# A change to a kernel

A Trainium2 kernel in Tile for eight cores. Each change is traced through the code before it is run; then its result is given, and at the end why.

## The inputs

From the reference program:

~~~python
D_MODEL = 1024
BATCH = 1
SEQ = 512
DEPTH = 2
GRID_W = 64
CTX_LEN = 256
EPS = 1e-6
FOURIER_HEADS = 4
FOURIER_HEAD_DIM = D_MODEL // 8
FOURIER_WIDTH = FOURIER_HEADS * FOURIER_HEAD_DIM
HEAD_DIM = 64
N_Q_HEADS = (D_MODEL // 2) // HEAD_DIM
N_KV_HEADS = 2
GQA_GROUP = N_Q_HEADS // N_KV_HEADS
ATTN_WIDTH = N_Q_HEADS * HEAD_DIM
KV_WIDTH = N_KV_HEADS * HEAD_DIM
Q_END = FOURIER_WIDTH + ATTN_WIDTH
IN_WIDTH = Q_END + 2 * KV_WIDTH
MIX_WIDTH = FOURIER_WIDTH + ATTN_WIDTH
WINDOW = 128
BLOCK = 128
ROPE_THETA = 10000.0
POOL_WINDOWS = (2, 4, 8, 16)
POOL_GROUP = D_MODEL // len(POOL_WINDOWS)
FFN_HIDDEN = ((-(-8 * D_MODEL // 3)) + 255) // 256 * 256
N_EVEN = (DEPTH + 1) // 2
N_ODD = DEPTH // 2
kernel_name = "hybrid_fourier_window_pool_dit"
_drawn_inputs = setup_float32
def setup_float32(seed: int = 0) -> dict:
    key = jax.random.key(0)
    ks = jax.random.split(key, 18)
    f32 = jnp.float32
    def nrm(k, shape, s=1.0):
        return s * jax.random.normal(k, shape, f32)
    return {
        'x': nrm(ks[0], (BATCH, SEQ, D_MODEL)),
        'c': nrm(ks[1], (BATCH, D_MODEL)),
        'ctx': nrm(ks[2], (BATCH, CTX_LEN, D_MODEL)),
        'c_ctx': nrm(ks[3], (D_MODEL,)),
        'ada_w': nrm(ks[4], (DEPTH, D_MODEL, 6 * D_MODEL), 0.5 * D_MODEL ** -0.5),
        'ada_b': nrm(ks[5], (DEPTH, 6 * D_MODEL), 0.02),
        'norm_mix_g': 1.0 + nrm(ks[6], (DEPTH, D_MODEL), 0.05),
        'norm_ffn_g': 1.0 + nrm(ks[7], (DEPTH, D_MODEL), 0.05),
        'mix_in_w': nrm(ks[8], (N_EVEN, D_MODEL, IN_WIDTH), D_MODEL ** -0.5),
        'mix_out_w': nrm(ks[9], (N_EVEN, MIX_WIDTH, D_MODEL), MIX_WIDTH ** -0.5),
        'attn_sink': nrm(ks[10], (N_EVEN, N_Q_HEADS), 0.5),
        'pool_w': nrm(ks[11], (N_ODD, len(POOL_WINDOWS), POOL_GROUP, POOL_GROUP), POOL_GROUP ** -0.5),
        'pool_scale': 1.0 + nrm(ks[12], (N_ODD, D_MODEL), 0.1),
        'ffn_w1': nrm(ks[13], (DEPTH, D_MODEL, FFN_HIDDEN), D_MODEL ** -0.5),
        'ffn_w3': nrm(ks[14], (DEPTH, D_MODEL, FFN_HIDDEN), D_MODEL ** -0.5),
        'ffn_w2': nrm(ks[15], (DEPTH, FFN_HIDDEN, D_MODEL), FFN_HIDDEN ** -0.5),
        'final_g': 1.0 + nrm(ks[16], (D_MODEL,), 0.05),
    }
def setup_float32(seed=0):
    import zlib
    import numpy as np
    out = dict(_drawn_inputs(seed))
    spreads = {}
    factors = {'ctx': 3.798, 'norm_mix_g': 3.625, 'norm_ffn_g': 2.669, 'attn_sink': 8.0}
    for name, (base, spread) in spreads.items():
        noise = np.random.default_rng([zlib.crc32(name.encode()), seed]).standard_normal(out[name].shape)
        drawn = base * np.exp(spread * noise) if base else spread * noise
        out[name] = __import__('jax').numpy.asarray(drawn.astype(out[name].dtype))
    for name, factor in factors.items():
        out[name] = (out[name] * factor).astype(out[name].dtype)
    return out
def setup_inputs():
    return {k: jnp.asarray(v).astype(jnp.bfloat16) for k, v in setup_float32(0).items()}
~~~

## The kernel

This version passes the check below. Parts that the changes do not touch are left out, as marked.

~~~python
import numpy as np
import ml_dtypes
import concourse.bass as bass
from concourse import mybir
ALL = ("core_a", "core_b", "hbm")
BF = mybir.dt.bfloat16
F32 = mybir.dt.float32
H16 = mybir.dt.float16
AF = mybir.ActivationFunctionType
OP = mybir.AluOpType
GROUPS = [list(range(8))]
EPS = 1e-6
MT = [(0, 128), (128, 128), (256, 96)]
SHARE = {"og0": "wout", "og1": "wout2", "rc20": "xt", "rc21": "ada2", "ob00": "dft", "ob01": "xT",
         "hg10": "hg00", "hg11": "hg01", "ob10": "dft", "ob11": "xT", "rc30": "xt", "rc31": "ada2", "gT10": "gT00", "gT11": "gT01",
         "wps": "cT", "wp": "ct", "B1bc": "ada1", "xh0": "qT", "xh1": "kT", "s00": "r1", "s01": "r2", "s10": "kcn", "s11": "ub",
         "zz0": "wkc", "zz1": "wvc", "of0": "qn", "of1": "zc"}
CH = [dict(n0=31, n0p=32, t0=0, n1=30, n1p=32, a=-8, st=30, w=46), dict(n0=33, n0p=33, t0=248, n1=34, n1p=34, a=232, st=34, w=50)]
def input_shard_spec():
    return {
        "ffn_w1": (None, None, ALL),
        "ffn_w3": (None, None, ALL),
        "ffn_w2": (None, ALL, None),
    }
def _bf(a):
    return np.ascontiguousarray(np.asarray(a, dtype=np.float64).astype(np.float32).astype(ml_dtypes.bfloat16))
def _hf(a):
    return np.ascontiguousarray(np.asarray(a, dtype=np.float64).astype(np.float16))
def _tables():
# ... lines 30 to 44 left out
    R = np.zeros((64, 64))
# ... lines 46 to 53 left out
    ident = np.eye(128)
# ... lines 55 to 73 left out
def kernel(tc, ins, outs):
    nc = tc.nc
    out = outs[0]
    T = {k: nc.inline_tensor(v, name="tab_" + k) for k, v in _tables().items()}
    V, A, G, PE, S = nc.vector, nc.scalar, nc.gpsimd, nc.tensor, nc.sync
    sb = tc.sbuf_pool(name="sb", bufs=1)
    with sb as sb, tc.sbuf_pool(name="wk", bufs=2) as wk, tc.manual_schedule():
        def T_(shape, dt, name):
            return sb.tile(shape, dt, name=name, tag=SHARE.get(name, name))
        hist = []
        depth = [5]
        def after(inst, name):
            tc.add_manual_dep(inst, name, mybir.DependencyInfo(mybir.DependencyClass.Sync, mybir.DependencyReason.DATA), reason="order")
        def ld(o, i):
            d = S.dma_start(out=o, in_=i)
            if len(hist) >= depth[0]:
                after(d.ins, hist[-depth[0]].name)
            hist.append(d.ins)
            return d
        rows1 = T_([16, 128], BF, "rows1")
        A.dma_start(out=rows1[0:8, :], in_=ins["c"][0, :].rearrange("(k p) -> k p", p=128))
        A.dma_start(out=rows1[8:16, :], in_=ins["c_ctx"][:].rearrange("(k p) -> k p", p=128))
        ident = T_([128, 128], BF, "ident")
        A.dma_start(out=ident[:], in_=T["ident"][:, :])
# ... lines 98 to 101 left out
        ones = T_([128, 128], BF, "ones")
# ... lines 103 to 106 left out
        A.activation(out=tset[:, 2:3], in_=ones[:, 0:1], func=AF.Silu)
# ... lines 108 to 156 left out
        w1, w3, w2 = [], [], []
        def load_w2(l, c):
            for m, (o, n) in enumerate(MT):
                ld(c[0:n, m, :], ins["ffn_w2"][l, o:o + n, :])
# ... lines 161 to 190 left out
        onesg = T_([128, 128], BF, "onesg")
# ... lines 192 to 194 left out
        epst = T_([1, 2, 64], BF, "epst")
# ... lines 196 to 203 left out
        sqf = [T_([128, 8, 64], BF, f"sqf{z}") for z in range(2)]
# ... lines 205 to 209 left out
        def rstd(dst, x, fill=(), raw=False):
            fill = list(fill)
            shp = list(dst.shape)
            ya = wk.tile([128, 50], F32, name="nwa", tag="nwa")
            yb = wk.tile([128, 50], F32, name="nwb", tag="nwb")
            y, t = (q[0:shp[0], 0:shp[1]] for q in (ya, yb))
            def f():
                if fill:
                    fill.pop(0)()
            if raw:
                xe = wk.tile([128, 50], F32, name="nwx", tag="nwx")
                xs = xe[0:shp[0], 0:shp[1]]
                V.tensor_scalar(out=xs, in0=x, scalar1=1.0 / 1024, scalar2=EPS, op0=OP.mult, op1=OP.add)
                f()
                x = xs
            V.tensor_scalar(out=y.bitcast(mybir.dt.int32), in0=x.bitcast(mybir.dt.int32), scalar1=-0.5, scalar2=1594946424.6, op0=OP.mult, op1=OP.add)
            f()
            V.tensor_tensor(out=t, in0=y, in1=y, op=OP.mult)
            f()
            V.tensor_tensor(out=t, in0=t, in1=x, op=OP.mult)
            f()
            V.scalar_tensor_tensor(out=t, in0=t, scalar=-2.253378666136723, in1=t, op0=OP.add, op1=OP.mult)
            f()
            V.scalar_tensor_tensor(out=dst, in0=t, scalar=2.282568482986885, in1=y, op0=OP.add, op1=OP.mult)
            while fill:
                f()
        def win_ap(t, off, st, n, w):
            return bass.AP(t.tensor, t.offset + off * t.ap[-1][0], [list(t.ap[0]), [st * t.ap[-1][0], n], [t.ap[-1][0], w]])
        with tc.psum_pool(name="ps", bufs=8) as pp:
            def P(name):
                return pp.tile([128, 512], F32, name=name, tag="ps")
            junkp = pp.tile([128, 512], F32, name="wj", tag="ps")
            def warm(n):
                for _ in range(n):
                    PE.matmul(junkp[:], lhsT=ones[:], rhs=wz[:], start=True, stop=True)
# ... lines 245 to 256 left out
            flip = [0]
            def copy(dst, src, eng=None):
                flip[0] ^= 1
                if eng is V or (eng is None and flip[0]):
                    V.tensor_copy(out=dst, in_=src)
                else:
                    A.copy(out=dst, in_=src)
            def stat6(i, eng):
                src = xt[:, i, :] if i < 4 else ct[:, i - 4, :]
                junk = wk.tile([128, 1024], BF, name="junk", tag=f"junk{i % 2}", bufs=1)
                if eng is A:
                    A.activation(out=junk[:], in_=src, func=AF.Square, accum_out=ss[:, i:i + 1])
                else:
                    V.scalar_tensor_tensor(out=junk[:], in0=src, scalar=1.0, in1=src, op0=OP.mult, op1=OP.mult,
                                           accum_out=ss[:, i:i + 1])
            def xtrans(half, engs):
                for j in range(0, 8, 2):
                    p = P("xT")
                    for jj in range(2):
                        for i in range(2):
                            PE.matmul(p[:, jj * 256 + i * 128:jj * 256 + (i + 1) * 128],
                                      lhsT=xt[:, half * 2 + i, (j + jj) * 128:(j + jj + 1) * 128],
                                      rhs=ident[:], start=True, stop=True)
                    copy(xT[:, j:j + 2, half * 256:(half + 1) * 256], p[:].rearrange("p (a b) -> p a b", a=2), engs[j // 2])
            def ctrans():
                for j in range(0, 8, 2):
                    p = P("cT")
                    for jj in range(2):
                        for i in range(2):
                            PE.matmul(p[:, jj * 256 + i * 128:jj * 256 + (i + 1) * 128],
                                      lhsT=ct[:, i, (j + jj) * 128:(j + jj + 1) * 128],
                                      rhs=ident[:], start=True, stop=True)
                    copy(cT[:, j:j + 2, :], p[:].rearrange("p (a b) -> p a b", a=2), A)
            def ada(w, nm, two, name, P=P, eng=V, blk=None):
                n = 2 if two else 1
                p = P("ada")
# ... lines 293 to 339 left out
            G.tensor_tensor(out=wvc[:], in0=wuv[:, :, 128:192], in1=A1[:, 1, :].unsqueeze(2).to_broadcast([128, 8, 64]), op=OP.mult)
            G.tensor_tensor(out=wuA[:, 5:8, :], in0=wuv[:, 5:8, :], in1=A1[:, 0, 5:8].unsqueeze(2).to_broadcast([128, 3, 192]), op=OP.mult)
            xtrans(1, (A, A, A, A))
            rstd(rr[:, 0:4], ss[:, 0:4], [lambda k=k: V.tensor_scalar(out=wqA[:, k, :], in0=wqk[:, k, :], scalar1=A1[:, 0, k:k + 1], scalar2=None, op0=OP.mult) for k in range(8)], True)
            pqk = P("qk")
            def qk(hh):
                for k in range(8):
                    PE.matmul(pqk[:, hh * 256:(hh + 1) * 256], lhsT=wqA[:, k, :], rhs=xT[:, k, hh * 256:(hh + 1) * 256], start=(k == 0), stop=(k == 7))
# ... lines 348 to 350 left out
            def mkdg(z):
                dgs[z] = T_([128, 128], H16, f"dg{z}")[:]
                V.tensor_scalar(out=dgs[z], in0=ident[:], scalar1=rr[:, z:z + 1], scalar2=None, op0=OP.mult)
            for z in range(4):
                mkdg(z)
                PE.matmul(prb[:, z * 128:(z + 1) * 128], lhsT=ones[:], rhs=dgs[z], start=True, stop=True)
            qk(1)
            pbq = P("bq")
# ... lines 359 to 372 left out
            V.tensor_copy(out=bq[0:64, 1:2], in_=pbq[0:64, 1:2])
            V.scalar_tensor_tensor(out=r1[:], in0=qn[:], scalar=bq[:, 0:1], in1=rope[:, 0, :], op0=OP.add, op1=OP.mult)
            V.scalar_tensor_tensor(out=r2[:], in0=qn[:], scalar=bq[:, 0:1], in1=rope[:, 1, :], op0=OP.add, op1=OP.mult)
            pub = P("ub")
            for k in range(8):
# ... lines 378 to 380 left out
            pq = P("q")
            PE.matmul(pq[0:64, :], lhsT=rot[:, 0, :], rhs=r1[:], start=True, stop=False)
            PE.matmul(pq[0:64, :], lhsT=rot[:, 1, :], rhs=r2[:], start=False, stop=True)
            pk = P("k")
            PE.matmul(pk[0:64, :], lhsT=rot[:, 2, :], rhs=r1[:], start=True, stop=False)
            PE.matmul(pk[0:64, :], lhsT=rot[:, 3, :], rhs=r2[:], start=False, stop=True)
            rstd(rr[:, 4:6], ss[:, 4:6], [lambda k=k: V.tensor_scalar(out=wuA[:, k, :], in0=wuv[:, k, :], scalar1=A1[:, 0, k:k + 1], scalar2=None, op0=OP.mult) for k in range(5)], True)
            qT = T_([64, 512], H16, "qT")
            kT = T_([64, 512], H16, "kT")
# ... lines 390 to 395 left out
            for z in range(4, 6):
                mkdg(z)
                PE.matmul(prb[:, (z - 4) * 128:(z - 3) * 128], lhsT=ones[:], rhs=dgs[z], start=True, stop=True)
            A.copy(out=rbc[:, 512:768], in_=prb[:, 0:256])
            ub = T_([128, 256], F32, "ub")
# ... lines 401 to 404 left out
            kcT = T_([64, 256], H16, "kcT")
            V.tensor_scalar(out=kcT[:], in0=kcn[:], scalar1=bq[0:64, 1:2], scalar2=None, op0=OP.add)
            uv = T_([128, 4, 192], H16, "uv")
            vc = T_([128, 2, 64], H16, "vc")
            def uv_mm(i):
                p = P("uv")
                for k in range(8):
                    PE.matmul(p[:, 0:192], lhsT=xT[:, k, i * 128:(i + 1) * 128], rhs=wuA[:, k, :], start=(k == 0), stop=(k == 7))
                return lambda: V.scalar_tensor_tensor(out=uv[:, i, :], in0=p[:, 0:192], scalar=rr[:, i:i + 1], in1=ub[:, 0:192], op0=OP.mult, op1=OP.add)
        psum2 = tc.psum_pool(name="ps2", bufs=2, reuse_waits="tile")
        if True:
            pp = psum2.__enter__()
            def P(name):
                return pp.tile([128, 512], F32, name=name, tag="ps", bufs=3)
            def P2(name):
                return pp.tile([128, 1024], F32, name=name, tag="ps2", bufs=2)
            def PS(name):
                return pp.tile([128, 512], F32, name=name, tag="po", bufs=1)
            po = PS("po")
            st = {}
            tail = []
            def scores(i, part=False):
                nbs = [b for b in (i - 1, i + 1) if 0 <= b < 4]
                keys = ["c0", "c1", i] + nbs
                W = len(keys) * 128
                s = P2("s")
                q = qT[:, i * 128:(i + 1) * 128]
                PE.matmul(s[:, 256:384], lhsT=q, rhs=kT[:, i * 128:(i + 1) * 128], start=True, stop=True)
                for n, b in enumerate(nbs):
                    c0 = 384 + n * 128
                    PE.matmul(s[:, c0:c0 + 128], lhsT=ident[:], rhs=(mL if b < i else mR), start=True, stop=False)
                    PE.matmul(s[:, c0:c0 + 128], lhsT=q, rhs=kT[:, b * 128:(b + 1) * 128], start=False, stop=True)
                PE.matmul(s[:, W:W + 1], lhsT=ident[:], rhs=sink[:], start=True, stop=True)
                st[i] = (keys, W, s)
                if not part:
                    scores_ctx(i)
            def scores_ctx(i):
                PE.matmul(st[i][2][:, 0:256], lhsT=qT[:, i * 128:(i + 1) * 128], rhs=kcT[:], start=True, stop=True)
            def smax(i):
                keys, W, s = st[i]
                nmx = wk.tile([128, 1], F32, name="nmx", tag="nmx")
                V.tensor_reduce(out=nmx[:], in_=s[:, 0:W + 1], op=OP.max, axis=mybir.AxisListType.X, negate=True)
                pr = wk.tile([128, 641], H16, name="pr", tag="pr")
                den = wk.tile([128, 1], F32, name="den", tag="den")
                A.activation(out=pr[:, 0:W + 1], in_=s[:, 0:W + 1], func=AF.Exp, bias=nmx[:], scale=1.0, accum_out=den[:])
                st[i] += (pr, den)
            def smdiv(i):
                den = st[i][4]
                rden = wk.tile([128, 1], F32, name="rden", tag="rden")
                V.reciprocal(out=rden[:], in_=den[:])
                dd = wk.tile([128, 128], H16, name="dd", tag="dd")
                V.tensor_scalar(out=dd[:], in0=ident[:], scalar1=rden[:], scalar2=None, op0=OP.mult)
                st[i] += (dd,)
            def ptrans(i):
                ptrans_mm(i)
                ptrans_out(i)
            def ptrans_mm(i):
                keys, W, s, pr, den, dd = st[i]
                pt = [P("pt"), P("pt")]
                for n in range(len(keys)):
                    PE.matmul(pt[n // 2 if n < 4 else 1][:, (n % 2 if n < 2 else n - 2) * 128:(n % 2 if n < 2 else n - 2) * 128 + 128], lhsT=pr[:, n * 128:(n + 1) * 128], rhs=dd[:], start=True, stop=True)
                st[i] += (pt,)
            def ptrans_out(i):
                pt = st[i][6]
                W = st[i][1]
                ptb = wk.tile([128, 640], H16, name="ptb", tag="ptb")
                V.tensor_copy(out=ptb[:, 0:256], in_=pt[0][:, 0:256])
                A.copy(out=ptb[:, 256:W], in_=pt[1][:, 0:W - 256])
                st[i] += (ptb,)
            def pv(i):
                keys, W, s, pr, den, dd, pt, ptb = st[i]
                for n, b in enumerate(keys):
                    vv = vc[:, int(b[1]), :] if isinstance(b, str) else uv[:, b, 128:192]
                    PE.matmul(po[64:128, i * 128:(i + 1) * 128], lhsT=vv, rhs=ptb[:, n * 128:(n + 1) * 128], start=(n == 0), stop=(n == len(keys) - 1))
            rcm = [T_([128, 8, c["w"]], H16, f"rcm{z}") for z, c in enumerate(CH)]
            def mixsend(z, cc=None):
                if cc:
                    inc = cc.remote_dma_broadcast_einops(rcm[z][:], sndm[z][:], remote_sem=cc.sems[1], rearrange="R p S f -> S p R f")
                    cc.wait_inc(cc.sems[1], inc, acquire=[rcm[z][:]])
                    return
                with tc.collective(replica_groups=GROUPS, shared_outs=[rcm[z][:]], sems=1, stream=f"c{z}") as cc:
                    (s,) = cc.sems
                    inc = cc.remote_dma_broadcast_einops(rcm[z][:], sndm[z][:], remote_sem=s, rearrange="R p S f -> S p R f")
                    cc.wait_inc(s, inc, acquire=[rcm[z][:]])
            xr = [T_([128, 8, c["w"]], BF, f"xr{z}") for z, c in enumerate(CH)]
            def resid(z):
                w = CH[z]["w"]
                p = P2("xr") if z == 0 else P("xr")
                for j in range(8):
                    PE.matmul(p[:, j * w:(j + 1) * w], lhsT=xw[z][:, j * 128:(j + 1) * 128], rhs=ident[0:w, 0:w], start=True, stop=True)
                V.tensor_tensor(out=xr[z][:], in0=p[:, 0:8 * w].rearrange("p (a b) -> p a b", a=8),
                                in1=poolt[:, z * 46:z * 46 + w].unsqueeze(1).to_broadcast([128, 8, w]), op=OP.mult)
            zc = T_([128, 2, 512], H16, "zc")
            def four(cs):
                p = P("z")
                for k in range(4):
                    PE.matmul(p[:], lhsT=uv[:, k, 0:128], rhs=dft[:, cs, k, :], start=(k == 0), stop=(k == 3))
                if cs == 0:
                    A.copy(out=zc[:, cs, :], in_=p[:])
                else:
                    A.copy(out=zc[:, cs, 0:256], in_=p[:, 0:256])
                    V.tensor_copy(out=zc[:, cs, 256:512], in_=p[:, 256:512])
# ... lines 507 to 521 left out
            for i in range(2):
                V.scalar_tensor_tensor(out=vc[:, i, :], in0=pvc[:, i * 64:(i + 1) * 64], scalar=rr[:, 4 + i:5 + i], in1=ub[:, 192:256], op0=OP.mult, op1=OP.add)
            f1()
            f2 = uv_mm(2)
# ... lines 526 to 539 left out
            for cs in range(2):
                PE.matmul(py[0:64, :], lhsT=chan[:, cs * 64:(cs + 1) * 64], rhs=zc[:, cs, :], start=(cs == 0), stop=(cs == 1))
            V.tensor_copy(out=sndm[0][64:128, 1:8, :], in_=win_ap(po[64:128, :], 22, 30, 7, 46))
            A.copy(out=sndm[0][64:128, 0, 8:46], in_=po[64:128, 0:38])
            tail[:] = [V.tensor_copy(out=sndm[0][0:64, 1:8, :], in_=win_ap(py[0:64, :], 22, 30, 7, 46)).ins.name]
            A.copy(out=sndm[0][0:64, 0, 8:46], in_=py[0:64, 0:38])
            ada(ada2, 4, False, "e2", P2, A, (cc, e2e))
            e2 = e2e
            mixsend(0, cc)
            blk.__exit__(None, None, None)
            scores(2)
            V.tensor_copy(out=sndm[1][0:64, 0:7, :], in_=win_ap(py[0:64, :], 232, 34, 7, 50))
            A.copy(out=sndm[1][0:64, 7, 0:42], in_=py[0:64, 470:512])
            smax(2)
            for q in hist[gate1:]:
                after(q, tail[0])
            m2 = T_([128, 32], F32, "m2")
            g1c, g2c = m2[:, 0:8], m2[:, 24:32]
            A2 = T_([128, 8], F32, "A2")
            def mod2():
                V.tensor_tensor(out=m2[:], in0=e2[:].rearrange("p r m -> p (r m)"), in1=bT[:, 16:48], op=OP.add)
                V.scalar_tensor_tensor(out=A2[:], in0=m2[:, 16:24], scalar=1.0, in1=nf0, op0=OP.add, op1=OP.mult)
                V.tensor_copy(out=hn0[0][:, :, 31], in_=m2[:, 8:16])
            def headB():
                V.tensor_copy(out=sndm[1][64:128, 0:7, :], in_=win_ap(po[64:128, :], 232, 34, 7, 50))
                A.copy(out=sndm[1][64:128, 7, 0:42], in_=po[64:128, 470:512])
                mixsend(1)
            h = [T_([128, 8, c["w"]], F32, f"h{z}") for z, c in enumerate(CH)]
            h2 = [T_([128, 8, c["n1"]], F32, f"h2{z}") for z, c in enumerate(CH)]
            joint = []
            def gather(z, hg, hn, cc=None):
                if cc:
                    inc = cc.remote_dma_broadcast_einops(hg[:], hn[:].rearrange("p a b -> p (a b)"), remote_sem=cc.sems[1], repeat="R p f -> S p R f")
                    cc.wait_inc(cc.sems[1], inc, acquire=[hg[:]])
                    return
                with tc.collective(replica_groups=GROUPS, shared_outs=[hg[:]], sems=1, stream=f"c{z}") as cc:
                    inc = cc.remote_dma_broadcast_einops(hg[:], hn[:].rearrange("p a b -> p (a b)"), remote_sem=cc.sems[0], repeat="R p f -> S p R f")
                    cc.wait_inc(cc.sems[0], inc, acquire=[hg[:]])
            def stat_sq(hh, n, two=False):
                sq = wk.tile([128, 8, 50], BF, name="sq", tag="sq")
                pss = P2("ss") if two else PS("ss")
                for z in range(2):
                    A.activation(out=sq[:, z * 4:z * 4 + 4, 0:n], in_=hh[:, z * 4:z * 4 + 4, :], func=AF.Square)
                return sq, pss
            def stat_mm(sp, n):
                sq, pss = sp
                for e in range(2):
                    PE.matmul(pss[:, 0:n], lhsT=ones[0:1, :], rhs=epst[:, e, 0:n], start=(e == 0), stop=False)
                for j in range(8):
                    PE.matmul(pss[:, 0:n], lhsT=onesg[:], rhs=sq[:, j, 0:n], start=False, stop=(j == 7))
            def stat_r(sp, n, fill=()):
                rb = wk.tile([128, 50], F32, name="rb", tag="rb")
                rstd(rb[:, 0:n], sp[1][:, 0:n], fill)
                return rb
            def pre_scale(hh, n, A_):
                hA = wk.tile([128, 8, 50], F32, name="hA", tag="hA")
                G.tensor_tensor(out=hA[:, :, 0:n], in0=hh[:], in1=A_[:].unsqueeze(2).to_broadcast([128, 8, n]), op=OP.mult)
                return hA
            def norm_out(hA, sp, n, dst):
                rb = stat_r(sp, n)
                V.tensor_tensor(out=dst, in0=hA[:, :, 0:n], in1=rb[:, 0:n].unsqueeze(1).to_broadcast([128, 8, n]), op=OP.mult)
            hg0 = [T_([128, 8, 8 * c["n0p"]], H16, f"hg0{z}") for z, c in enumerate(CH)]
            hn0 = [T_([128, 8, c["n0p"]], H16, f"hn0{z}") for z, c in enumerate(CH)]
            opfirst = []
            def outproj(z):
                w = CH[z]["w"]
                hh = h[z]
                tmp = wk.tile([128, 8, 50], F32, name="tmp", tag="tmp", bufs=1)
                sq = wk.tile([128, 8, 50], BF, name="sq", tag="sq")
                for jh in range(2):
# ... lines 610 to 616 left out
                    if z == 0 and jh == 0:
                        mod2()
                    js = slice(jh * 4, jh * 4 + 4)
                    V.tensor_tensor(out=tmp[:, js, 0:w], in0=p[:, 0:4 * w].rearrange("p (a b) -> p a b", a=4),
                                    in1=g1c[:, js].unsqueeze(2).to_broadcast([128, 4, w]), op=OP.mult)
                    V.tensor_tensor(out=hh[:, js, :], in0=tmp[:, js, 0:w], in1=xr[z][:, js, :], op=OP.add)
                    A.activation(out=sq[:, js, 0:w], in_=hh[:, js, :], func=AF.Square)
                    yield
                hA = pre_scale(hh, w, A2)
                yield
                sp = sq, (P("ss") if z == 0 else PS("ss"))
                stat_mm(sp, w)
                rb = stat_r(sp, w)
                n0 = CH[z]["n0"]
                own = bass.ds((pidv + 8) if z == 0 else (16 - pidv), n0)
                late[:] = [V.tensor_tensor(out=hn0[z][:, :, 0:n0], in0=hA[:, :, own], in1=rb[:, own].unsqueeze(1).to_broadcast([128, 8, n0]), op=OP.mult).ins.name]
                gather(z, hg0[z], hn0[z])
                yield
            first = []
            gTs = {}
            bcs = [T_([128, 6], F32, f"bc{l}") for l in range(2)]
            def up(l, z, rhs, n1, nb, lo=0, width=0):
                nt, nm = 8 * n1, 8 * nb
                gT = T_([128, 3, width or nt], H16, f"gT{l}{z}")
                bc = bcs[l]
                if width:
                    gTs[z] = gT
                    G.memset(gT[:, :, (0 if z == 0 else 280):(8 if z == 0 else 288)], 0.0)
                for m, (o, n) in enumerate(MT):
                    acc = []
                    for w_i, w in enumerate((w1[l], w3[l])):
                        acc.append(PA("h13"))
                        for k in range(8):
                            if k == 4 and m == 2 and w_i and l == 1 and z == 0:
                                yield None
                            mm = PE.matmul(acc[w_i][0:n, 0:nm], lhsT=w[:, k, o:o + n], rhs=rhs(k), start=(k == 0), stop=(k == 7))
                            first.append(mm.ins.name)
                        if z == 0:
                            A.copy(out=bc[0:n, 3 * w_i + m:3 * w_i + m + 1], in_=acc[w_i][0:n, n1:n1 + 1])
                        if w_i == 0:
                            av = acc[0][0:n, 0:nm].rearrange("p (a b) -> p a b", a=8)[:, :, 0:n1]
                            s1 = wk.tile([128, 512], BF, name="s1", tag="s1")
                            A.activation(out=s1[0:n, 0:nt].rearrange("p (a b) -> p a b", a=8), in_=av, func=AF.Silu, bias=bc[0:n, m:m + 1])
                        yield None
                    av = acc[1][0:n, 0:nm].rearrange("p (a b) -> p a b", a=8)[:, :, 0:n1]
                    V.scalar_tensor_tensor(out=gT[0:n, m, lo:lo + nt].rearrange("p (a b) -> p a b", a=8), in0=av, scalar=bc[0:n, 3 + m:4 + m],
                                           in1=s1[0:n, 0:nt].rearrange("p (a b) -> p a b", a=8), op0=OP.add, op1=OP.mult)
                    if width and z == 1:
                        G.tensor_copy(out=gT[0:n, m, 0:16], in_=gTs[0][0:n, m, 240:256])
                    yield gT
            def up0(z):
                c = CH[z]
                t = hg0[z][:].rearrange("p r (j t) -> p r j t", j=8)
                nb = c["n0"] + (z == 0)
                return up(0, z, lambda k: t[:, :, k, 0:nb], c["n0"], nb, *((8, 256), (16, 288))[z])
            ob0 = [T_([128, 8, 8, c["w"]], H16, f"ob0{z}") for z, c in enumerate(CH)]
            rc2 = [T_([128, 8, 8 * c["w"]], H16, f"rc2{z}") for z, c in enumerate(CH)]
            def a2a(z, rc, ob, cc=None):
                if cc:
                    inc = cc.remote_dma_broadcast_einops(rc[:], ob[:].rearrange("p s j t -> p s (j t)"), remote_sem=cc.sems[0], rearrange="R p S f -> S p R f")
                    cc.wait_inc(cc.sems[0], inc, acquire=[rc[:]])
                    return
                with tc.collective(replica_groups=GROUPS, shared_outs=[rc[:]], sems=1, stream=f"c{z}") as cc:
                    inc = cc.remote_dma_broadcast_einops(rc[:], ob[:].rearrange("p s j t -> p s (j t)"), remote_sem=cc.sems[0], rearrange="R p S f -> S p R f")
                    cc.wait_inc(cc.sems[0], inc, acquire=[rc[:]])
            def scaled(eng, dst, src, col):
                if eng is A:
                    A.activation(out=dst, in_=src, func=AF.Copy, scale=col)
                else:
                    eng.tensor_scalar(out=dst, in0=src, scalar1=col, scalar2=None, op0=OP.mult)
            def down0(z, gT, pat):
                c = CH[z]
                nt = (256, 288)[z]
                pj = {}
                def mm(j, ms):
                    if j not in pj:
                        pj[j] = (PA if 3 <= j < (7 if z else 5) else P)("dn")
                    for m in ms:
                        n = MT[m][1]
                        PE.matmul(pj[j][:, 0:nt], lhsT=w2[0][0:n, m, j * 128:(j + 1) * 128], rhs=gT[0:n, m, :], start=(m == 0), stop=(m == 2))
                for j in range(3):
                    mm(j, (0, 1))
                for j in range(8):
                    mm(j, (2,) if j < 3 else (0, 1, 2))
                    p = pj[j]
                    scaled(pat[j], ob0[z][:, :, j, :], win_ap(p[:], 0, c["st"], 8, c["w"]), g2c[:, j:j + 1])
                    yield
                a2a(z, rc2[z], ob0[z], joint[0] if z == 1 else None)
            def rsum(rc, n, out, res, n1=None):
                t = rc[:].rearrange("p r (j t) -> p r j t", j=8)
                for jh in range(2):
                    js = slice(4 * jh, 4 * jh + 4)
                    p = P("sm")
                    for r in range(8):
                        PE.matmul(p[:, 0:4 * n], lhsT=ident[:], rhs=t[:, r, js, :], start=(r == 0), stop=(r == 7))
                    V.tensor_tensor(out=out[:, js, 0:n1 or n], in0=p[:, 0:4 * n].rearrange("p (a b) -> p a b", a=4)[:, :, 0:n1 or n], in1=res[:, js, :], op=OP.add)
            hg1 = [T_([128, 8, 8 * c["n1p"]], H16, f"hg1{z}") for z, c in enumerate(CH)]
            def chain1(z, fill=(), mid=None):
                c = CH[z]
                w, n1 = c["w"], c["n1"]
                rsum(rc2[z], w, h[z], h[z])
                sp = stat_sq(h[z], w)
                yield
                stat_mm(sp, w)
                yield
                rb = stat_r(sp, w, fill)
                xh = T_([128, 8, w], H16, f"xh{z}")
                V.tensor_tensor(out=xh[:], in0=h[z][:], in1=rb[:, 0:w].unsqueeze(1).to_broadcast([128, 8, w]), op=OP.mult)
                yield
                s1, s2, s3, s4 = (T_([128, 8, w], H16, f"s{q}{z}") for q in range(4))
                zz = T_([128, 8, n1], H16, f"zz{z}")
                zb = T_([128, 8, n1], H16, f"zb{z}")
                cnt = poolt[:, 96 + z * 240:96 + z * 240 + 8 * n1].rearrange("p (a b) -> p a b", a=8)
                G.tensor_tensor(out=zz[:], in0=xh[:, :, 8:8 + n1], in1=cnt, op=OP.mult)
                V.tensor_tensor(out=s1[:, :, 1:w], in0=xh[:, :, 0:w - 1], in1=xh[:, :, 1:w], op=OP.add)
                if mid:
                    mid()
                V.tensor_tensor(out=s2[:, 2:8, 2:w - 1], in0=s1[:, 2:8, 1:w - 2], in1=s1[:, 2:8, 3:w], op=OP.add)
                V.tensor_tensor(out=s3[:, 4:8, 4:w - 3], in0=s2[:, 4:8, 2:w - 5], in1=s2[:, 4:8, 6:w - 1], op=OP.add)
                def sub(g, sg):
                    V.tensor_tensor(out=zb[:, 2 * g:2 * g + 2, :], in0=sg[:, 2 * g:2 * g + 2, 8:8 + n1], in1=zz[:, 2 * g:2 * g + 2, :], op=OP.subtract)
                sub(0, s1)
                V.tensor_tensor(out=s4[:, 6:8, 8:w - 8], in0=s3[:, 6:8, 4:w - 12], in1=s3[:, 6:8, 12:w - 4], op=OP.add)
                sub(1, s2)
                sub(2, s3)
                sub(3, s4)
                yield
                p = P("pl")
                for g in range(4):
                    for m in range(2):
                        j = 2 * g + m
                        for k in range(2):
                            PE.matmul(p[:, j * n1:(j + 1) * n1], lhsT=wps[:, 2 * g + k, m * 128:(m + 1) * 128], rhs=zb[:, 2 * g + k, :],
                                      start=(k == 0), stop=(k == 1))
                tmp = wk.tile([128, 8, 50], F32, name="tmp", tag="tmp", bufs=1)
                V.tensor_tensor(out=tmp[:, :, 0:n1], in0=p[:, 0:8 * n1].rearrange("p (a b) -> p a b", a=8),
                                in1=igp[z][:], op=OP.mult)
                V.tensor_tensor(out=h2[z][:], in0=tmp[:, :, 0:n1], in1=h[z][:, :, 8:8 + n1], op=OP.add)
                sp = stat_sq(h2[z], n1)
                hA = pre_scale(h2[z], n1, A4)
                yield
                stat_mm(sp, n1)
                yield
                norm_out(hA, sp, n1, hn1[z][:, :, 0:n1])
                gather(z, hg1[z], hn1[z], joint[0] if z == 0 else None)
            def up1(z):
                c = CH[z]
                t = hg1[z][:].rearrange("p r (j t) -> p r j t", j=8)
                nb = c["n1"] + (z == 0)
                return up(1, z, lambda k: t[:, :, k, 0:nb], c["n1"], nb)
            ob1 = [T_([128, 8, 8, c["n1p"]], H16, f"ob1{z}") for z, c in enumerate(CH)]
            rc3 = [T_([128, 8, 8 * c["n1p"]], H16, f"rc3{z}") for z, c in enumerate(CH)]
            def down1(z, gT, pat):
                n1 = CH[z]["n1"]
                nt = 8 * n1
                if z == 0:
                    G.memset(ob1[0][:, :, :, 30:32], 0.0)
                pj = {}
                def mm(j, ms):
                    if j not in pj:
                        pj[j] = (PA if 3 <= j < (7 if z else 5) else P)("dn")
                    for m in ms:
                        n = MT[m][1]
                        PE.matmul(pj[j][:, 0:nt], lhsT=w2[1][0:n, m, j * 128:(j + 1) * 128], rhs=gT[0:n, m, :], start=(m == 0), stop=(m == 2))
                for j in range(3):
                    mm(j, (0, 1))
                for j in range(8):
                    mm(j, (2,) if j < 3 else (0, 1, 2))
                    p = pj[j]
                    scaled(pat[j], ob1[z][:, :, j, 0:n1], p[:, 0:nt].rearrange("p (a b) -> p a b", a=8), m3[:, 32 + j:33 + j])
                    yield
                a2a(z, rc3[z], ob1[z])
            hfgs = [T_([128, 8, 64], H16, f"hfg{z}") for z in range(2)]
            for z in range(2):
                G.memset(hfgs[z][:], 0.0)
            sel = T_([128, 64], F32, "sel")
            V.tensor_tensor(out=sel[:], in0=ident[:, 0:64], in1=ident[:, 64:128], op=OP.add)
            def final(z):
                n1, n1p = CH[z]["n1"], CH[z]["n1p"]
                rsum(rc3[z], n1p, hfb[z], h2[z], n1)
                pss = PS("fs")
                for jh in range(2):
                    A.activation(out=sqf[z][:, 4 * jh:4 * jh + 4, 0:n1], in_=hfb[z][:, 4 * jh:4 * jh + 4, 0:n1], func=AF.Square)
                hfg = hfgs[z]
                V.tensor_tensor(out=hfg[:, :, 0:n1], in0=hfb[z][:, :, 0:n1], in1=gfc[:].unsqueeze(2).to_broadcast([128, 8, n1]), op=OP.mult)
                yield
                stat_mm((sqf[z], pss), 64)
                pf = [PA("fin"), PA("fin")]
                for j4 in range(4):
                    for dh in range(2):
                        PE.matmul(pf[j4 // 2][dh * 64:(dh + 1) * 64, j4 % 2 * 128:(j4 % 2 + 1) * 128], lhsT=hfg[:, dh * 4 + j4, :], rhs=ident[:],
                                  start=True, stop=True)
                yield
                rcol = T_([128, 1], F32, f"rcol{z}")
                sj = wk.tile([128, 64], F32, name="sj", tag="sj")
                V.scalar_tensor_tensor(out=sj[:], in0=pss[:, 0:64], scalar=1.0, in1=sel[:], op0=OP.mult, op1=OP.mult, accum_out=rcol[:])
                rfin = T_([128, 1], F32, f"rfin{z}")
                rstd(rfin[:], rcol[:])
                of = T_([128, 512], BF, f"of{z}")
                V.tensor_scalar(out=of[:, 0:256], in0=pf[0][:, 0:256], scalar1=rfin[:], scalar2=None, op0=OP.mult)
                A.activation(out=of[:, 256:512], in_=pf[1][:, 0:256], func=AF.Copy, scale=rfin[:])
                og = T_([128, 8, 512], BF, f"og{z}")
                base = z * 240
                oo = [og[dh * 64:dh * 64 + n1, :, :] for dh in range(2)]
                with tc.collective(replica_groups=GROUPS, shared_outs=oo, sems=2, stream=f"c{z}") as cc:
                    for dh in range(2):
                        inc = cc.remote_dma_broadcast_einops(oo[dh], of[dh * 64:dh * 64 + n1, :], remote_sem=cc.sems[dh], repeat="R p f -> S p R f")
                    for dh in range(2):
                        cc.wait_inc(cc.sems[dh], inc, acquire=[oo[dh]])
                yield
                for dh in range(2):
                    (A if dh and z else S).dma_start(out=out[0, base:base + 8 * n1, dh * 512:(dh + 1) * 512].rearrange("(r t) f -> t r f", r=8), in_=oo[dh])
                yield
            def warm(n):
                p = PA("wj")
                for _ in range(n):
                    PE.matmul(p[:, 0:512], lhsT=ones[:], rhs=wz[:], start=True, stop=True)
            def steps(g, n):
                r = None
                for _ in range(n):
                    r = next(g, r)
                return r
            def PA(name):
                return P2(name)
            oA, oB = outproj(0), outproj(1)
            NOP = lambda: None
            steps(oA, 2)
            scores(3)
# ... lines 845 to 854 left out
            pv(2)
            warm(3)
            smdiv(3)
            ptrans_mm(3)
            warm(1)
            ptrans_out(3)
            pv(3)
            headB()
            warm(1)
            g = up0(0)
            steps(g, 2)
            psum2.__exit__(None, None, None)
            psum3 = tc.psum_pool(name="ps3", bufs=2, reuse_waits="tile")
            pp = psum3.__enter__()
            def P(name):
                return pp.tile([128, 512], F32, name=name, tag="ps", bufs=3)
            def PA(name):
                return pp.tile([128, 512], F32, name=name, tag="pa", bufs=4)
            def PS(name):
                return pp.tile([128, 512], F32, name=name, tag="po", bufs=1)
            PS("first"), PA("second")
            igp = [T_([128, 8, c["n1"]], F32, f"igp{z}") for z, c in enumerate(CH)]
            steps(g, 1)
            resid(1)
            steps(oB, 3)
            steps(g, 2)
            steps(oB, 1)
            e3 = ada(ada3, 5, False, "e3", P, A)
            for q in hist[gate_at + 2:gate_f1]:
                after(q, opfirst[2])
            gT = steps(g, 4)
            d = down0(0, gT, [V, A] * 4)
            steps(d, 9)
            m3 = T_([128, 40], F32, "m3")
            V.tensor_tensor(out=m3[:], in0=e3[:].rearrange("p r m -> p (r m)"), in1=bT[:, 48:88], op=OP.add)
            A3 = T_([128, 8], F32, "A3")
            V.scalar_tensor_tensor(out=A3[:], in0=m3[:, 0:8], scalar=1.0, in1=nm1, op0=OP.add, op1=OP.mult)
            gp = T_([128, 8], F32, "gp")
            V.tensor_tensor(out=gp[:], in0=m3[:, 8:16], in1=psc, op=OP.mult)
            A4 = T_([128, 8], F32, "A4")
            V.scalar_tensor_tensor(out=A4[:], in0=m3[:, 24:32], scalar=1.0, in1=nf1, op0=OP.add, op1=OP.mult)
            V.tensor_copy(out=hn1[0][:, :, 30], in_=m3[:, 16:24])
            wps = T_([128, 8, 256], BF, "wps")
            G.tensor_tensor(out=wps[:], in0=wp[:], in1=A3[:].unsqueeze(2).to_broadcast([128, 8, 256]), op=OP.mult)
            gB = up0(1)
            nf = len(first)
            steps(gB, 3)
            for q in hist[gate_f1:]:
                after(q, first[nf])
            for z, c in enumerate(CH):
                G.tensor_tensor(out=igp[z][:], in0=pinv[:, z * 240:z * 240 + 8 * c["n1"]].rearrange("p (a b) -> p a b", a=8), in1=gp[:].unsqueeze(2).to_broadcast([128, 8, c["n1"]]), op=OP.mult)
            steps(gB, 1)
            res = []
            cA = chain1(0, [NOP] * 4 + [lambda: steps(gB, 1)], lambda: res.append(steps(gB, 1)))
            steps(cA, 1)
            steps(gB, 2)
            steps(cA, 1)
            steps(gB, 1)
            steps(cA, 1)
            steps(cA, 1)
            blk = tc.collective(replica_groups=GROUPS, shared_outs=[rc2[1][:], hg1[0][:]], sems=2, stream="c1")
            joint.append(blk.__enter__())
            d = down0(1, res[0], [V, A, V, A, A, V, A, V])
            steps(d, 4)
            steps(cA, 1)
            steps(d, 5)
            steps(cA, 2)
            blk.__exit__(None, None, None)
            ps = PS("gf")
            PE.matmul(ps[:, 0:8], lhsT=rows3[:], rhs=ident[0:8, 0:8], start=True, stop=True)
            gfc = T_([128, 8], F32, "gfc")
            A.copy(out=gfc[:], in_=ps[:, 0:8])
            warm(7)
            gA = up1(0)
            cB = chain1(1)
            steps(cB, 1)
            steps(gA, 1)
            steps(cB, 1)
            steps(gA, 1)
            steps(cB, 2)
            steps(gA, 3)
            steps(cB, 1)
            steps(gA, 3)
            steps(cB, 1)
            steps(gA, 1)
            steps(cB, 1)
            gT = steps(gA, 1)
            d = down1(0, gT, [A, A, A, V, A, V, A, V])
            steps(d, 6)
            warm(3)
            gB = up1(1)
            steps(gB, 1)
            steps(d, 3)
            gT = steps(gB, 8)
            steps(down1(1, gT, [V, A] * 4), 9)
            fA, fB = final(0), final(1)
            steps(fA, 3)
            warm(2)
            steps(fB, 3)
            steps(fA, 1)
            steps(fB, 1)
            psum3.__exit__(None, None, None)
~~~

## The check

Each version is built for the chip and then run in the instruction-level simulator with its race detector on. The run must end, and the outputs must be finite and agree with the reference within bounds. A version can fail by a data race, a semaphore race, a deadlock, NaN or inf, wrong values, a read of memory that it has not written, or a refusal by the build. The simulator fills memory that was never written with NaN and refuses most reads of bytes that still belong to an earlier tile. Tile gives a tile its slot at its first write; tiles of one tag take their slots in the order in which the code first writes them, while other ready work may be reordered; a deadlock over slots is found when the kernel is built.

## Change 1, to the kernel above

~~~diff
--- before.py
+++ after.py
@@ -696,11 +696,19 @@
                         PE.matmul(pj[j][:, 0:nt], lhsT=w2[0][0:n, m, j * 128:(j + 1) * 128], rhs=gT[0:n, m, :], start=(m == 0), stop=(m == 2))
                 for j in range(3):
                     mm(j, (0, 1))
-                for j in range(8):
+                for j in range(7):
                     mm(j, (2,) if j < 3 else (0, 1, 2))
                     p = pj[j]
                     scaled(pat[j], ob0[z][:, :, j, :], win_ap(p[:], 0, c["st"], 8, c["w"]), g2c[:, j:j + 1])
                     yield
+                hw = 3 * c["st"] + c["w"]
+                for i, eng in enumerate((V, A)):
+                    p = (P if z or not i else PA)("dn")
+                    for m in range(3):
+                        n = MT[m][1]
+                        PE.matmul(p[:, 0:hw], lhsT=w2[0][0:n, m, 896:1024], rhs=gT[0:n, m, i * 4 * c["st"]:i * 4 * c["st"] + hw], start=(m == 0), stop=(m == 2))
+                    scaled(eng, ob0[z][:, 4 * i:4 * i + 4, 7, :], win_ap(p[:], 0, c["st"], 4, c["w"]), g2c[:, 7:8])
+                yield
                 a2a(z, rc2[z], ob0[z], joint[0] if z == 1 else None)
             def rsum(rc, n, out, res, n1=None):
                 t = rc[:].rearrange("p r (j t) -> p r j t", j=8)
@@ -752,6 +760,7 @@
                 V.tensor_tensor(out=tmp[:, :, 0:n1], in0=p[:, 0:8 * n1].rearrange("p (a b) -> p a b", a=8),
                                 in1=igp[z][:], op=OP.mult)
                 V.tensor_tensor(out=h2[z][:], in0=tmp[:, :, 0:n1], in1=h[z][:, :, 8:8 + n1], op=OP.add)
+                yield
                 sp = stat_sq(h2[z], n1)
                 hA = pre_scale(h2[z], n1, A4)
                 yield
@@ -780,17 +789,23 @@
                         PE.matmul(pj[j][:, 0:nt], lhsT=w2[1][0:n, m, j * 128:(j + 1) * 128], rhs=gT[0:n, m, :], start=(m == 0), stop=(m == 2))
                 for j in range(3):
                     mm(j, (0, 1))
-                for j in range(8):
+                for j in range(7):
                     mm(j, (2,) if j < 3 else (0, 1, 2))
                     p = pj[j]
                     scaled(pat[j], ob1[z][:, :, j, 0:n1], p[:, 0:nt].rearrange("p (a b) -> p a b", a=8), m3[:, 32 + j:33 + j])
                     yield
+                hw = nt // 2
+                for i, eng in enumerate((V, A)):
+                    p = (P if z or not i else PA)("dn")
+                    for m in range(3):
+                        n = MT[m][1]
+                        PE.matmul(p[:, 0:hw], lhsT=w2[1][0:n, m, 896:1024], rhs=gT[0:n, m, i * hw:(i + 1) * hw], start=(m == 0), stop=(m == 2))
+                    scaled(eng, ob1[z][:, 4 * i:4 * i + 4, 7, 0:n1], p[:, 0:hw].rearrange("p (a b) -> p a b", a=4), m3[:, 39:40])
+                yield
                 a2a(z, rc3[z], ob1[z])
             hfgs = [T_([128, 8, 64], H16, f"hfg{z}") for z in range(2)]
             for z in range(2):
                 G.memset(hfgs[z][:], 0.0)
-            sel = T_([128, 64], F32, "sel")
-            V.tensor_tensor(out=sel[:], in0=ident[:, 0:64], in1=ident[:, 64:128], op=OP.add)
             def final(z):
                 n1, n1p = CH[z]["n1"], CH[z]["n1p"]
                 rsum(rc3[z], n1p, hfb[z], h2[z], n1)
@@ -800,18 +815,18 @@
                 hfg = hfgs[z]
                 V.tensor_tensor(out=hfg[:, :, 0:n1], in0=hfb[z][:, :, 0:n1], in1=gfc[:].unsqueeze(2).to_broadcast([128, 8, n1]), op=OP.mult)
                 yield
-                stat_mm((sqf[z], pss), 64)
+                for e in range(2):
+                    PE.matmul(pss[:, 0:1], lhsT=ones[0:1, :], rhs=epst[:, e, 0:1], start=(e == 0), stop=False)
+                for j in range(8):
+                    PE.matmul(pss[:, 0:1], lhsT=sqf[z][:, j, :].unsqueeze(1).to_broadcast([128, 2, 64]), rhs=onesg[:, 0:1], start=False, stop=(j == 7))
                 pf = [PA("fin"), PA("fin")]
                 for j4 in range(4):
                     for dh in range(2):
                         PE.matmul(pf[j4 // 2][dh * 64:(dh + 1) * 64, j4 % 2 * 128:(j4 % 2 + 1) * 128], lhsT=hfg[:, dh * 4 + j4, :], rhs=ident[:],
                                   start=True, stop=True)
                 yield
-                rcol = T_([128, 1], F32, f"rcol{z}")
-                sj = wk.tile([128, 64], F32, name="sj", tag="sj")
-                V.scalar_tensor_tensor(out=sj[:], in0=pss[:, 0:64], scalar=1.0, in1=sel[:], op0=OP.mult, op1=OP.mult, accum_out=rcol[:])
                 rfin = T_([128, 1], F32, f"rfin{z}")
-                rstd(rfin[:], rcol[:])
+                rstd(rfin[:], pss[:, 0:1])
                 of = T_([128, 512], BF, f"of{z}")
                 V.tensor_scalar(out=of[:, 0:256], in0=pf[0][:, 0:256], scalar1=rfin[:], scalar2=None, op0=OP.mult)
                 A.activation(out=of[:, 256:512], in_=pf[1][:, 0:256], func=AF.Copy, scale=rfin[:])
@@ -915,9 +930,11 @@
             blk = tc.collective(replica_groups=GROUPS, shared_outs=[rc2[1][:], hg1[0][:]], sems=2, stream="c1")
             joint.append(blk.__enter__())
             d = down0(1, res[0], [V, A, V, A, A, V, A, V])
-            steps(d, 4)
+            steps(d, 5)
             steps(cA, 1)
-            steps(d, 5)
+            steps(d, 3)
+            steps(cA, 1)
+            steps(d, 1)
             steps(cA, 2)
             blk.__exit__(None, None, None)
             ps = PS("gf")
@@ -933,7 +950,7 @@
             steps(gA, 1)
             steps(cB, 2)
             steps(gA, 3)
-            steps(cB, 1)
+            steps(cB, 2)
             steps(gA, 3)
             steps(cB, 1)
             steps(gA, 1)
@@ -941,7 +958,7 @@
             gT = steps(gA, 1)
             d = down1(0, gT, [A, A, A, V, A, V, A, V])
             steps(d, 6)
-            warm(3)
+            warm(1)
             gB = up1(1)
             steps(gB, 1)
             steps(d, 3)
~~~

### Trace

1. Diff in order.
 - `down0`: the loop stops at j=6. Column block 7 becomes two matmul groups over halves of `gT`, in tiles of tag "ps" or "pa", written to `ob0[z][:, 4i:4i+4, 7, :]`.
 - `chain1`: one extra `yield` after `h2[z]`.
 - `down1`: the same split, into `ob1[z]`.
 - `sel`, `rcol` and `sj` are deleted.
 - `final`: the statistic becomes a [128,1] PSUM column, with `sqf` as stationary operand through a zero-step view and `onesg[:, 0:1]` as moving operand; `rstd` reads it directly.
 - Driver: new step counts for `d`, `cA` and `cB`; `warm(3)` becomes `warm(1)`.

2. `down0` indices. For z=0, `hw = 3 * c["st"] + c["w"]` = 90+46 = 136. Half 0 reads gT columns 0:136 and half 1 reads 120:256; the tile has width 256. For z=1, hw = 102+50 = 152, and the halves are 0:152 and 136:288 of 288. The old window for shard s began at 30s or 34s. The new one for half 1, a=0 begins at 120 or 136, which is shard 4. The last window ends at 136 or 152, exactly hw, so no unwritten PSUM column is read. The destination is [128,4,w] against a source of [128,4,w].

3. `w2[0][0:n, m, 896:1024]` equals the old j=7 slice, and `g2c[:, 7:8]` the old scale. m=0 carries start and m=2 carries stop. Each half has its own tile, hence its own bank, so the first_mm clearing of a whole bank that the Trainium skill describes (PSUM page) cannot cut another open group: `mm(j, (0, 1))` for j<3 leaves three groups open, but these are closed by j=2, before block 7 starts.

4. Does some byte of `ob0` or `ob1` stay unwritten? Blocks 0..6 cover all eight shards, and block 7 covers shards 0..3 and 4..7. In `down1`, hw = 120 for z=0 and 136 for z=1; gT has width 240 or 272, and `p[:, 0:hw]` splits as 4×30 or 4×34. The padding columns 30:32 of `ob1[0]` are still set by `G.memset(ob1[0][:, :, :, 30:32], 0.0)` for every j. For z=1, n1p = n1 = 34. Coverage is complete.

5. PSUM slots. The third pool has "ps" 3, "pa" 4 and "po" 1, eight banks in all. In `down0(0)` tag ps sees dn0, dn1, dn2, dn5, dn6, dn7a; dn7a follows dn2, whose `scaled` was issued at j=2. dn7b takes pa, behind dn3 and dn4 and older, already read tiles. In `down0(1)`, dn3..dn6 take pa, while ps sees dn0, dn1, dn2, then `pl` from the chain, then dn7a and dn7b. `pl` needs dn0 read (j=0, issued), dn7a needs dn1 read, dn7b needs dn2 read. Every release lies earlier on V or A, and none of those ops waits on a later matmul.

6. `down1(0)`, interleaved with `warm(1)` and `up1(1)`: tag pa sees dn3, dn4, wj, h13 (m=0, w1), dn7b, h13 (m=0, w3). The fifth tile reuses dn3's slot, read at j=3 within `steps(d, 6)`. The sixth reuses dn4's, read at j=4. The wj tile has no reader and frees after its matmul. The seventh is h13 (m=1, w1) behind wj, and the eighth sits behind h13 (m=0, w1), whose Silu is issued in the same step as its matmuls. No cycle forms.
 In `down1(1)`, dn7a and dn7b take ps behind dn0 and dn1, both read.

7. Do V and A collide on one bank in block 7? The first half is read by V and the second by A, from two live tiles, which never share a bank. The PE writes of the second half go to a bank other than the one V reads. That closes the collision.

8. Step counts. `down0` and `down1` yield 7+1 = 8 times, and the ninth step runs `a2a`. `steps(d, 9)` for z=0 fits. For z=1, 5+3+1 = 9. In `down1(0)`, 6+3 = 9; in `down1(1)`, 9.
 `chain1` now yields seven times: stat_sq, stat_mm, xh, zb, h2, the second stat_sq, the second stat_mm. The eighth step gathers. For cA: four steps before the block, then 1+1+2 = 4, giving 8. For cB: 1+1+2+2+1+1 = 8. Both finish.

9. Semaphores of the joint block. `a2a(z, rc2[z], ob0[z], joint[0] ...)` uses sems[0] and runs in d's ninth step, before the last `steps(cA, 2)`, whose second step gathers with sems[1]. Both still occur before `blk.__exit__`, in the old order, and each has its own semaphore. No increment is added anywhere.

10. Does the new yield expose a shared buffer? Between h2 and stat_sq the caller runs only d steps 6 to 8, which write `ob0[1]`. `h2[0]` has its own tag, `tmp` is already read, and `sq` and `hA` are first written at the later step. The "po" tile from `stat_sq` gets its slot at its first matmul, in step 7. Its predecessor in chain A was read by `stat_r` in step 3. For cB, `PS("gf")` was read by `A.copy` into `gfc` before the first `stat_sq` tile, which `stat_r` reads in step 3.

11. `final`, values. Formerly pss[p,t] = Σ onesg[k,p]·sq[k,t] plus the epsilon term, and `sel` picked t = p mod 64. Now out[p,0] = Σ lhsT[k,p]·onesg[k,0], where lhsT column p = dh·64+t of the [128,2,64] broadcast is sq[k,t]. This is the same quantity if `onesg` is constant. The two epsilon matmuls give column 0 on all 128 partitions. The fills of `onesg` and `epst` (lines 192 to 203) are left out; the printed uses treat every column of `epst` as the same addend for different tokens, and every column of `onesg` as the same reducer.

12. Unwritten `sqf` columns? Only 0:n1 is written in `final`, with n1 = 30 or 34. The old `stat_mm((sqf[z], pss), 64)` read all 64 as moving operand. So the passing version shows those columns hold finite data. In the new form a bad column would reach only its own partition, so exposure does not grow.

13. Operand legality. The stationary view has 128 partitions from dim 0 and then steps 0 and 1 along the row: element steps inside the partition, which the Trainium skill allows for dims after the first (SBUF page). It has 128 columns and M = 128, matching `pss[:, 0:1]`. Both operands are bf16. N = 1 is already used by `rhs=sink[:]`. The Trainium skill does not forbid a zero step in the stationary operand; whether the builder accepts a three-dim lhsT is not shown in the printed lines, which leaves some risk.

14. `rstd(rfin[:], pss[:, 0:1])`: dst is [128,1], and x is fp32 PSUM with an int32 bitcast read, the same form as `rstd(rb[:, 0:n], sp[1][:, 0:n], fill)`. Each V op takes one PSUM tensor input: `in0=t, in1=x` has t in SBUF. Partitions with t ≥ n1 come out finite, as before. The tile of `final(1)` waits for V's two reads of `final(0)`, issued in `steps(fA, 3)` before `steps(fB, 3)`.

15. Deletions. `sel`, `rcol` and `sj` have no remaining printed reader, and no manual dependency names their instructions. `warm(1)` still writes only a junk tile.

16. Weighing. Indices, coverage, slots, step counts and semaphore order all close. The riskiest new access is the broadcast stationary operand in `final`; `sqf[z][:, j, :].unsqueeze(1).to_broadcast([128, 2, 64])` gives exactly the 128 columns of the output partitions and reads bytes the earlier form also read. The forecast is a pass, with a builder refusal of that view as the leading alternative.

Verdict before the run: it passes the check (chance of passing: 86 in 100).

### Result

The version was refused by the build.

~~~text
AssertionError: matmul: the stationary operand (lhsT) lowers to [[512, 128], [0, 2], [1, 64]], which must be a [K, M] pattern with exactly one free dimension (got 3 dims including the partition dim); slice or rearrange lhsT so its free dims merge (the compiler back end: "RHS AP can only have one free dimension")
~~~

## Trying a fix

Step 13 named this risk. The message's [512, 128] is the partition dimension of `sqf[z]`; [0, 2] and [1, 64] come from `unsqueeze(1).to_broadcast([128, 2, 64])` and cannot merge. Two 64-column stationary reads, one per output half, supply the same 128 sums without a copy.

~~~diff
--- before.py
+++ after.py
@@ -819,5 +819,6 @@
                     PE.matmul(pss[:, 0:1], lhsT=ones[0:1, :], rhs=epst[:, e, 0:1], start=(e == 0), stop=False)
                 for j in range(8):
-                    PE.matmul(pss[:, 0:1], lhsT=sqf[z][:, j, :].unsqueeze(1).to_broadcast([128, 2, 64]), rhs=onesg[:, 0:1], start=False, stop=(j == 7))
+                    for dh in range(2):
+                        PE.matmul(pss[dh * 64:(dh + 1) * 64, 0:1], lhsT=sqf[z][:, j, :], rhs=onesg[:, 0:1], start=False, stop=(j == 7))
                 pf = [PA("fin"), PA("fin")]
                 for j4 in range(4):
~~~

Each stationary view now has one free dimension of 64, and the `pf` matmuls already write the same partition halves. The epsilon matmuls set the written-bits of column 0 on all four quadrants, so both halves accumulate. Eight matmuls are added per `final`, but no tile. What remains is a possible check against closing a 128-partition group by halves, and the left-out fills of `onesg` and `epst`. A pass is likely. Chance of passing: 85 in 100.

The patched version passed the check.

The run confirms that the build accepts `lhsT=sqf[z][:, j, :]` and that the outputs agree with the reference; the patched version was not run on a chip. It also shows that a group opened over 128 partitions may be accumulated into and closed by halves. The patch cures the fault. It keeps the change and gives up only the single matmul per `j`: sixteen stand in place of eight. No other printed `lhsT` needs mending.

## Why change 1 failed

The rule that decides the case comes from the message: a stationary operand has exactly one free dimension. An outer step merges with a unit-step run of 64 only if it is 64, and a broadcast's step is 0. Before the change, `stat_mm` kept clear of this: it passed `onesg[:]` as `lhsT` and the data as `rhs=sq[:, j, 0:n]`, and `sel` picked each partition's token afterwards.

On a chip. The build refuses this version, so no program exists and nothing reaches a chip.

The trace in hindsight. Step 13 visited the right line. It cleared the view with the rule that dims after the first are element steps inside the partition. That rule says where an operand's bytes lie, not how many free dims the stationary operand may have. The step left open whether the builder accepts "a three-dim lhsT", and step 16 still forecast a pass, which the verdict put at 86 in 100.

The printed code pointed the other way. Every other printed `lhsT`, such as `hfg[:, dh * 4 + j4, :]` or `xw[z][:, j * 128:(j + 1) * 128]`, has a single free dim. Among the printed matmul operands, views whose free dims do not merge, such as `t[:, :, k, 0:nb]`, appear only as `rhs`. That does not state the refusal, but it left the new view without a precedent.

Steps 2, 8 and 9 hold on a recount: halves of 136 and 152 columns, eight steps of `chain1`, and the two sends of the joint block before its exit. Step 12 has a slip that did not decide the result: through the zero-step view a bad column t would reach two partitions, t and 64 + t, not "only its own partition".

To carry over. When a change passes a broadcast or rearranged view as a matmul's `lhsT`, write out its [step, count] list and check that everything after the partition dim merges into one free dim. Precedents among `rhs` operands, or the rule on partition addressing, do not settle that.
